# A change to a kernel

A Trainium2 kernel in raw Bass. Each change is traced through the code before it is run; then its result is given, and at the end why.

## The inputs

From the reference program:

~~~python
D_MODEL = 1024
BATCH = 1
SEQ = 256
DEPTH = 1
D_MIX = D_MODEL
NSA_HEADS = 8
NSA_KV_GROUPS = 2
NSA_HEAD_DIM = 64
NSA_HPG = NSA_HEADS // NSA_KV_GROUPS
CMP_BLOCK = 32
CMP_STRIDE = 16
CMP_HIDDEN = 256
SLC_BLOCK = 64
SLC_TOPK = 8
WINDOW = 512
FORCE_SCORE = 1e4
GLA_HEADS = 4
GLA_DK = 64
GLA_DV = 128
GLA_GATE_RANK = 16
GLA_TAU = 16.0
GLA_CHUNK = 64
ROPE_THETA = 500000.0
ROT_DIM = NSA_HEAD_DIM // 4
D_FF = 2816
CONV_W = 3
EPS = 1e-6
Q_BLOCK = 64
NEG = -1e30
NSA_Q_W = NSA_HEADS * NSA_HEAD_DIM
NSA_KV_W = NSA_KV_GROUPS * NSA_HEAD_DIM
GLA_QK_W = GLA_HEADS * GLA_DK
GLA_V_W = GLA_HEADS * GLA_DV
IN_SPLITS = [NSA_Q_W, 6 * NSA_KV_W, 3 * NSA_HEADS, GLA_QK_W, GLA_QK_W, GLA_V_W, GLA_GATE_RANK, GLA_V_W]
D_IN = sum(IN_SPLITS)
GRID_W = 64
D_CONV = 1024
CONV_WIDTH = 3
N_HEADS = 8
N_KV_HEADS = 2
HEAD_DIM = 128
AXIS_DIM = HEAD_DIM // 2
ROPE_THETA_2 = 10000.0
Q_BLOCK_2 = 128
D_Q = N_HEADS * HEAD_DIM
D_KV = N_KV_HEADS * HEAD_DIM
N_GROUPS = 8
EXPERTS_PER_GROUP = 8
def setup_inputs(seed=0):
    out = dict(first_inputs(seed))
    for name, value in second_inputs(seed + 1).items():
        if name != "x":
            out[name + "_2"] = value
    return out
def setup_inputs(seed=0):
    import zlib
    import numpy as np
    out = dict(_drawn_inputs(seed))
    spreads = {}
    factors = {'nsa_q_norm': 3.837,
     'nsa_k_norm': 4.188,
     'cmp_pos_k': 5.382,
     'norm1_g_2': 2.675,
     'q_norm_g_2': 8.0,
     'k_norm_g_2': 8.0,
     'norm2_g_2': 3.097}
    for name, (base, spread) in spreads.items():
        noise = np.random.default_rng([zlib.crc32(name.encode()), seed]).standard_normal(out[name].shape)
        drawn = base * np.exp(spread * noise) if base else spread * noise
        out[name] = __import__('jax').numpy.asarray(drawn.astype(out[name].dtype))
    for name, factor in factors.items():
        out[name] = (out[name] * factor).astype(out[name].dtype)
    return out
~~~

## The kernel

This version passes the check below. Parts that the changes do not touch are left out, as marked.

~~~python
from contextlib import ExitStack
import numpy as np
import concourse.bass as bass
from concourse import mybir
F32 = mybir.dt.float32
I32 = mybir.dt.int32
U32 = mybir.dt.uint32
ALU = mybir.AluOpType
ACT = mybir.ActivationFunctionType
AX = mybir.AxisListType
P = 128
S = 256
D = 1024
KC = D // P
EPS = 1e-6
NEG = -1e30
QH, HD, G = 8, 64, 2
# ... lines 18 to 22 left out
FCH = FF // P
# ... lines 24 to 28 left out
NE, NG, EPG, DE = 64, 8, 8, 512
CAP = 32
ROUNDS = S // CAP
PAIRS = NE // 2
UNITS_PAIR = 6
CONST_COLS = dict(ident=P, slot_iota=CAP, before=P, ones=P, iota64=NE, causal3=3 * P, chunk_mask=P,
# ... lines 35 to 42 left out
def shape_constants():
# ... lines 44 to 56 left out
    put("slot_iota", np.broadcast_to(np.arange(CAP) + 1, (P, CAP)))
# ... lines 58 to 78 left out
U_FFN = len(UNITS)
# ... lines 80 to 84 left out
UNIT = {n: i for i, n in enumerate(UNITS)}
RING = 4
RING_SLOT = ([_u % RING for _u in range(U_FFN)] + [2 + _k % 2 for _k in range(FCH // 2)] + [0, 1, 3]
# ... lines 88 to 96 left out
PROD = {n: i for i, (n, _) in enumerate(PRODUCTS)}
BANKS = [(2 * (_i % 2), 2 * (_i % 2) + 1) for _i in range(len(PRODUCTS))]
# ... lines 99 to 111 left out
SCHEDULE2 += [("turn", 0, 0), ("part", "cb0", 0), ("turn", 1, 0)]
# ... lines 113 to 118 left out
SEVENS = ["gc", "wco", "ga", "wao"]
# ... lines 120 to 126 left out
def two_blocks(nc, t, out):
    with ExitStack() as ctx:
        def sb(name, shape, dt=F32):
            return ctx.enter_context(nc.sbuf_tensor(name, shape, dt))
        def sem(name):
            return ctx.enter_context(nc.semaphore(name))
        ps = ctx.enter_context(nc.psum_tensor("ps", [P, 8, 512], F32))
        arena = sb("arena", [P, 11, 4096])
        h = sb("h", [P, 2, D])
        hT = sb("hT", [P, KC, S])
        consts = sb("consts", [P, N_KEPT])
        gcol = sb("gcol", [P, 4, KC])
        router_w = sb("router_w", [P, KC, NG + NE])
# ... lines 140 to 145 left out
        moe_hid = sb("moe_hid", [P, DE])
# ... lines 147 to 159 left out
        def carve(flat):
            at = [0]
            def take(*shape):
                n = int(np.prod(shape))
                v = flat[:, at[0]:at[0] + n]
                at[0] += n
                assert at[0] <= flat.shape[1]
                if len(shape) == 2:
                    v = v.rearrange("p (a b) -> p a b", a=shape[0])
                elif len(shape) == 3:
# ... lines 170 to 178 left out
        DENSE_AT = {RING_SLOT[UNIT[n]]: at for n, at in (("wao0", 4), ("wao1", 5), ("wo0", 9), ("wo1", 10))}
        def dense_at(slot):
            return arena[:, DENSE_AT[slot], :]
# ... lines 182 to 239 left out
        cc_s, u_s, z_s = b1(4, S), b1(4, S), b1(4, S)
        cbz, o2T = b1(KC, S), b1(KC, S)
        x_sum_0 = b1(2, 4, P)
        xn2 = b1(2, D)
        w_sum_b = b1(4, 512)
        mrg = xn2.rearrange("p a b -> p (a b)").rearrange("p (c s) -> p c s", c=KC)
        def down_at(i):
            place = ((arena[:, 6, :], arena[:, 7, :], flat1[:, 10240:12288], dense_slot("downA"), dense_slot("downB"),
                      dense_slot("downC"))[(0, 0, 1, 1, 2, 3, 3, 4, 4, 5, 5)[i]])
            at = (0, 1, 0, 1, 0, 0, 1, 0, 1, 0, 1)[i] * 2048
            return place[:, at:at + 2048].rearrange("p (a n) -> p a n", a=2)
        x_sums7 = [x_sum_0, z_s.rearrange("p a (b s) -> p (a b) s", s=P).rearrange("p (i c) s -> p i c s", i=2)]
        w_sum_a = xn2.rearrange("p a b -> p (a b)").rearrange("p (c n) -> p c n", c=4)
        r1_, r2_, r3_, r4_ = moe_turned[:, 0, :], moe_turned[:, 1, :], moe_hid[:], moe_y[:]
        m_tok = flat1[:, 0:2 * D].rearrange("p (a n) -> p a n", a=2)
        g_tok = cbz.rearrange("p a b -> p (a b)").rearrange("p (a n) -> p a n", a=2)
        def bank7(g, product):
            return ps[:, 4 * (g % 2) + BANK7[product], :]
        def dense_slot(name):
            return dense_at(RING_SLOT[UNIT[name]])
# ... lines 260 to 265 stand in the diff
        slot, wmat = kept(2, NE), kept(2, NE)
        cmax = kept(1).bitcast(I32)
        m1 = carve(moe_turned.rearrange("p a b -> p (a b)"))
        lg = m1(2, NG + NE)
        g8, e8 = m1(2, 8), m1(2, 8)
        gi8u, ei8u = m1(2, 8).bitcast(U32), m1(2, 8).bitcast(U32)
        gi8, ei8 = m1(2, 8), m1(2, 8)
        gexp, gsum, pg = m1(2, 8), m1(2, 1), m1(2, 1)
        gohb = m1(2, 8)
        elm = m1(2, NE)
        dv, ex, den, rden, w1t, w2t, ngm = (m1(2, 1) for _ in range(7))
        oh1, oh2, assign = (m1(2, NE) for _ in range(3))
        cmax_f = m1(1)
        selw = wgate2[:].rearrange("p (a k s) -> p a k s", a=2, k=2)
        def w_sum(i, j):
            last_up = dense_slot(f"up{NPAIR - 1}")
            return last_up[:, j * 512:(j + 1) * 512] if i % 2 else (moe_turned[:, 0, :], moe_turned[:, 1, :], moe_hid[:])[j]
        u2, u3 = moe_y[:], moe_hid[:]
        silu, hid = moe_hid[64:128, :], moe_hid[0:64, :]
        aT, selwT = moe_turned[:, :, 0:256], moe_turned[:, :, 256:512]
        UP, GT, DN, HT = 4, 5, 6, 7
# ... lines 287 to 295 left out
        moe_loaded = [sem(f"moe_loaded{i}") for i in range(NSLOT)]
# ... lines 297 to 304 left out
        bank_filled, bank_emptied_dve, bank_emptied_act = sem("bank_filled"), sem("bank_emptied_dve"), sem("bank_emptied_act")
        emptied_sem = {"D": bank_emptied_dve, "A": bank_emptied_act}
        ident_in = sem("ident_in")
        cmp_rows_ready, cmp_rows_in = sem("cmp_rows_ready"), sem("cmp_rows_in")
        cmp_bias_ready, gelu_ready, cmp_kv_ready = (sem(n) for n in ("cmp_bias_ready", "gelu_ready", "cmp_kv_ready"))
        gates_ready = sem("gates_ready")
        tile_turned, heads_squared, heads_ms, heads_rms = (sem(n) for n in (
            "tile_turned", "heads_squared", "heads_ms", "heads_rms"))
        TURNED = {n: i + 1 for i, n in enumerate(("prm", "gates", "qk", "hidden", "khat", "kc", "probs"))}
        SQUARED = {n: i + 1 for i, n in enumerate(("k", "q", "gla"))}
        NORMED = {n: i + 1 for i, n in enumerate(("k", "q", "kc", "gla"))}
        roped, qkT_dve, qkT_act = (sem(n) for n in ("roped", "qkT_dve", "qkT_act"))
        ck_roped, kcT_ready = (sem(n) for n in ("ck_roped", "kcT_ready"))
        cmp_scored, cmp_masked, cmp_exp, cmp_scaled, pcT_ready = (sem(n) for n in (
            "cmp_scored", "cmp_masked", "cmp_exp", "cmp_scaled", "pcT_ready"))
        gate_logits, gate_abs, gate_log, cum_ready = (sem(n) for n in ("gate_logits", "gate_abs", "gate_log", "cum_ready"))
        exps_ready, gla_qk_ready, khat_ready, khat_rows = (sem(n) for n in ("exps_ready", "gla_qk_ready", "khat_ready", "khat_rows"))
        att_filled, att_masked, ds_filled, ds_taken, states_ready = (sem(n) for n in (
            "att_filled", "att_masked", "ds_filled", "ds_taken", "states_ready"))
        gla_o, gla_taken, gla_on, gla_turned, gla_oT, sil_ready = (sem(n) for n in (
# ... lines 325 to 335 stand in the diff
            "scores2", "nmx_2", "exp2", "scaled2", "turned2", "pT2", "o2", "o2T_ready"))
        seven_filled, seven_copied, seven_sums, w_sums7_ready, x_sums7_ready = (sem(n) for n in (
            "seven_filled", "seven_copied", "seven_sums", "w_sums7_ready", "x_sums7_ready"))
        sig_ready, merged, m_turned, mrg_ready = (sem(n) for n in ("sig_ready", "merged", "m_turned", "mrg_ready"))
# ... lines 340 to 352 stand in the diff
        def w_in_view(w, c0, n):
            return t[w][:, c0:c0 + n].rearrange("(p c) n -> p c n", c=KC)
        def w_nat_view(w, c0, n):
            return t[w][:, c0:c0 + n].rearrange("(c p) n -> p c n", p=P)
        w_down = t["w_down"].rearrange("(a p) n -> p a n", p=P)
        def unit_loads(name, slot):
            full = dense_at(slot).rearrange("p (c n) -> p c n", c=KC)
            if name[:2] == "up":
                k = int(name[2:])
                up = dense_at(slot).rearrange("p (c g n) -> p c g n", c=KC, g=2)
                return [(up[:, :, g, :], w_in_view("w_up", g * FF + k * 256, 256)) for g in range(2)]
            if name[:4] == "down":
                a = {"downA": 10, "downB": 14, "downC": 18}[name]
                return [(dense_at(slot).rearrange("p (a n) -> p a n", a=4), w_down[:, a:a + 4, :])]
            cols2 = {"q": Q20, "cc": CC0, "cx": CX0, "cb": CB0, "gc": GC0, "ga": GA0}
            if name == "cmp_in":
                return [(full[:, :, 0:256], w_in_view("w_in", KV0, 256)),
                        (full[:, :, 256:272], w_in_view("w_in", GLR0, 16)),
                        (full[:, :, 272:296], w_in_view("w_in", GATE0, 24))]
# ... lines 372 to 374 left out
            if name in ("cmp1k", "cmp1v"):
                src = t["cmp_w1_k" if name == "cmp1k" else "cmp_w1_v"]
                return [(dense_at(slot).rearrange("p (c n) -> p c n", n=256),
                         src.rearrange("(c p) n -> p c n", p=P))]
# ... lines 379 to 383 left out
            src = {"wout": "w_out", "wco": "w_conv_out_2", "wao": "w_attn_out_2", "wo": "w_o_2"}[name[:-1]]
            return [(full, w_nat_view(src, 512 * m, 512))]
# ... lines 386 to 392 left out
        def _(sp):
            for half in range(2):
                sp.dma_start(h_res[:, half, :], t["x"][half * P:(half + 1) * P, :]).then_inc(x_in, 16)
            def released(u):
                return u + 1
            def static_units(lo, hi):
                for u in range(lo, hi):
                    if slot_before(u) is not None:
                        sp.wait_ge(dense_used, released(slot_before(u)))
                    for dst, src in unit_loads(UNITS[u], RING_SLOT[u]):
                        sp.dma_start(dst, src).then_inc(dense_loaded[RING_SLOT[u]], 16)
            sp.dma_start(consts[:, 0:P], t["consts"][:, 0:P]).then_inc(ident_in, 16)
            static_units(0, 1)
            sp.dma_start(consts[:, P:N_KEPT], t["consts"][:, P:N_KEPT]).then_inc(consts_in, 16)
            sp.dma_start(consts_rest, t["consts"][:, N_KEPT:N_CONST]).then_inc(consts_in, 16)
            static_units(1, U_FFN + 3)
            sp.wait_ge(hT_dve, 12)
            sp.wait_ge(hT_act, 12)
            sp.dma_start(arena[:, 6, :].rearrange("p (a n) -> p a n", a=4), w_down[:, 0:4, :]).then_inc(down_loaded, 16)
            static_units(U_FFN + 3, U_FFN + 4)
            sp.dma_start(arena[:, 7, :].rearrange("p (a n) -> p a n", a=4), w_down[:, 4:8, :]).then_inc(down_loaded, 16)
            static_units(U_FFN + 4, U_FFN + 5)
            sp.dma_start(down_at(4), w_down[:, 8:10, :]).then_inc(down_loaded, 16)
            static_units(U_FFN + 5, U_FFN + 6)
            static_units(UNIT["downA"], UNIT["downB"])
            static_units(U_FFN + 6, U_FFN + 7)
# ... lines 419 to 424 stand in the diff
                return sp.dma_start(MOE_SLOTS[slot].rearrange("p (e n) -> p e n", e=2), src.rearrange("e p n -> p e n"))
            def load_whole(slot, k, expert):
                src = t[("w1", "w1", "w3", "w3", "w2", "w2")[k]][expert, :, :]
                return sp.dma_start(MOE_SLOTS[slot], src.rearrange("o p n -> p (o n)"))
            def moe_wait(unit):
                if unit < 3:
                    sp.wait_ge(attn2_done, 1)
                elif unit in (5, 6):
                    sp.wait_ge(m_turned, 4)
                elif unit == NSLOT - 1:
                    sp.wait_ge(gathered, 1)
                elif unit < NSLOT:
# ... lines 437 to 449 stand in the diff
                    load = load_whole(unit % NSLOT, k, slice(2 * pair + k % 2, 2 * pair + k % 2 + 1))
                load.then_inc(moe_loaded[unit % NSLOT], 16)
            sp.wait_ge(slots_ready, 1)
            fullest = nc.sync.value_load(cmax[0:1, 0:1], min_val=0, max_val=S)
            sp.wait_ge(scattered, SCATTERED_FIRST)
            with nc.sync.If(fullest > CAP):
                with nc.sync.Fori(0, (ROUNDS - 1) * PAIRS) as i:
                    g = i % PAIRS
                    sp.wait_ge(y_filled, i + PAIRS)
                    for k in range(UNITS_PAIR):
                        load_whole(k, k, bass.ds(g * 2 + k % 2, 1)).then_inc(over_loaded, 16)
            for half in range(2):
                for n, done in ((0, out_dve), (1, out_act)):
                    sp.wait_ge(done, half + 1)
                    sp.dma_start(out[half * P:(half + 1) * P, n * 512:(n + 1) * 512], h[:, half, n * 512:(n + 1) * 512]
                                 ).then_inc(out_done, 16)
            sp.wait_ge(out_done, 64)
        @block.gpsimd
        def _(pool):
# ... lines 469 to 471 left out
            for i, n in enumerate(("attn_norm", "ffn_norm", "norm1_g_2", "norm2_g_2")):
                pool.dma_start(gcol[:, i, :], t[n].rearrange("o (p c) -> p (o c)", c=KC)).then_inc(gcol_in, 16)
            for dst, src in ((A[0:88, :], cw[0:88, :]), (A[88:104, :], t["pe_k"].rearrange("(a b) n -> a (b n)", b=2)),
# ... lines 475 to 481 left out
                pool.dma_start(dst, src).then_inc(rows_in, 16)
            pool.dma_start(wgate2[0:16, :], t["gla_w_gate2"]).then_inc(small_in, 16)
            for i, n in enumerate(("cmp_w2_k", "cmp_w2_v")):
# ... lines 485 to 492 left out
            for half in range(2):
                for n in range(2):
                    pool.wait_ge(bank_emptied_dve, emptied("D", PROD[f"wo_h{half}"], n))
                    nc.gpsimd.tensor_copy(
                        h[:, half, :].rearrange("p (c n) -> p n c", c=KC)[:, n * 64:(n + 1) * 64, :],
                        h_res[:, half, n * 512:(n + 1) * 512].rearrange("p (n c) -> p n c", c=KC)).then_inc(h_moved, 1)
        GCOL_IN, ROWS_IN, SMALL_IN, GAINS_IN, LATE_IN = 16 * 4, 16 * 9, 16 * 3, 16 * 2, 16 * 4
        @block.tensor
        def _(pe):
            mm = nc.tensor.matmul
            turn = nc.tensor.transpose
            def slot_view(u):
                return dense_at(RING_SLOT[u]).rearrange("p (c n) -> p c n", c=KC)
            def norm_turn(k, src, half):
                view = src.rearrange("p a (n c) -> p a c n", c=KC)
                pe.wait_ge(xn_ready, 2 * k + half + 1)
                for c in range(KC):
                    last = turn(norm_bank(k, c, half), view[:, half, c, :], ident)
# ... lines 511 to 525 left out
            def part(name, xT, rows, q):
# ... lines 527 to 531 left out
                at = BANKS[step][bank]
# ... lines 533 to 536 left out
                if rows:
                    for c in range(4 * (q % 2), 4 * (q % 2) + 4):
                        last = mm(ps[:, at, :], xT[:, c, bank * P:(bank + 1) * P], w[:, c, :],
                                  start=(c == 0), stop=(c == KC - 1))
                else:
                    o = ps[:, at, (q % 2) * S:(q % 2 + 1) * S]
                    for c in range(KC):
                        last = mm(o, w[:, c, q * P:(q + 1) * P], xT[:, c, :], start=(c == 0), stop=(c == KC - 1))
# ... lines 545 to 558 left out
            for i in range(2):
                for c in range(KC):
                    last = mm(ps[:, 0, i * S:(i + 1) * S], w[:, c, i * P:(i + 1) * P], hT[:, c, :],
                              start=(c == 0), stop=(c == KC - 1))
            last.then_inc(bank_filled, 1)
            for c in range(KC):
                r0 = 64 * (c % 2)
                last = mm(ps[r0:r0 + 40, 1, 0:S], w[:, c, 256:296], hT[:, c, :], start=(c < 2), stop=(c >= KC - 2),
# ... lines 567 to 571 left out
            turn(ps[:, 7, 0:122], prm_rows[0:122, 0, :], ident[0:122, 0:122])
            turn(ps[:, 7, 128:249], prm_rows[0:121, 1, :], ident[0:121, 0:121]).then_inc(tile_turned, 1)
# ... lines 574 to 576 left out
            for half in range(2):
                last = turn(ps[:, 6, half * 64:half * 64 + 40], gg[0:40, half * P:(half + 1) * P], ident[0:40, 0:40])
# ... lines 579 to 593 left out
            for j in range(4):
                for half in range(2):
                    turn(ps[:, 4 + j // 2, (j % 2) * S + half * P:(j % 2) * S + (half + 1) * P],
                         zq[:, half, j * P:(j + 1) * P], ident)
            for br in range(2):
                for half in range(2):
                    last = turn(ps[:, 6, br * S + half * P:br * S + (half + 1) * P],
# ... lines 601 to 618 left out
            def scores_of1(k):
                j, br = divmod(k, 2)
                if k:
                    pe.wait_ge(masked1, k)
                for lo, keys, at in ((0, P, 0), (P, S, P)):
                    for g in range(G):
                        r = slice(HD * g, HD * g + HD)
                        last = mm(ps[:, 4 + g, at:at + keys], qT[r, j, lo:lo + P], kT[r, br, 0:keys],
                                  start=True, stop=True)
                last.then_inc(scores1, 1)
            def turn_of1(k):
# ... lines 630 to 633 left out
                for g in range(G):
                    for blk in range(3):
                        last = turn(ps[:, 6 + g, blk * P:(blk + 1) * P], s_buf[:, k % 2, g, blk * P:(blk + 1) * P], ident)
                last.then_inc(turned1, 1)
            def out_of1(k):
                j, br = divmod(k, 2)
# ... lines 640 to 643 left out
                at = (j % 2) * S
                for kb in range(2):
                    for g in range(G):
                        r, vcol = slice(HD * g, HD * g + HD), br * 256 + P + g * HD
                        last = mm(ps[r, 2, at + kb * P:at + S], zkv[:, kb, vcol:vcol + HD],
                                  pT[:, k % 2, g, kb * S:kb * P + S], start=(br == 0 and kb == 0), stop=False,
                                  skip_group_check=True)
                if br == 1:
                    r = slice(64 * (j % 2), 64 * (j % 2) + 64)
                    last = mm(ps[:, 2, at:at + S], vblk[r, :], pcT[r, j // 2, :], start=False, stop=True,
# ... lines 654 to 672 left out
            def gla_out(e):
                r0 = GDK * e
                for n in range(4):
# ... lines 676 to 679 left out
                    for c in (2 * half, 2 * half + 1):
                        if c == 0:
                            continue
# ... lines 683 to 687 left out
            def gla_turn(e):
                for n in range(4):
                    last = turn(ps[:, 3, n * P:(n + 1) * P], ogla[:, (4 * e + n) * P:(4 * e + n + 1) * P], ident)
                last.then_inc(gla_turned, 1)
            def wout(half, n, gla, between=None):
                w = slot_view(UNIT[f"wout{n}"])
                at = BANKS[PROD[f"wout_h{half}"]][n]
                for c in (4, 5, 6, 7) if gla else (0, 2, 1, 3):
                    x = oT_gla[:, c - 4, :] if gla else oT_nsa[:, c, :]
                    last = mm(ps[:, at, :], x[:, half * P:(half + 1) * P], w[:, c, :], start=(c == 4), stop=(c == 3),
# ... lines 698 to 707 left out
            for i in range(2):
                rows = slice(64 * i, 64 * i + CMP_ROWS)
                for m in range(2):
                    last = turn(ps[:, 6 + i, m * 64:m * 64 + CMP_ROWS], cmp_hid[rows, m * P:(m + 1) * P],
# ... lines 712 to 715 left out
            for c in range(2):
                for half in range(2):
                    last = turn(ps[:, 3, half * S + c * P:half * S + (c + 1) * P],
# ... lines 719 to 736 left out
            turn(ps[:, 7, 256:256 + NCMP], ckv[0:NCMP, 0:P], ident[0:NCMP, 0:NCMP]).then_inc(tile_turned, 1)
# ... lines 738 to 761 left out
            for b in range(2):
                for half in range(2):
                    last = turn(ps[:, 6, b * S + half * P:b * S + (half + 1) * P], pc[:, half * S + b * P:half * S + (b + 1) * P],
# ... lines 765 to 816 left out
            def ffn_up(s, loaded, k):
                slot = RING_SLOT[U_FFN + s]
                up = dense_at(slot).rearrange("p (c g n) -> p c g n", c=KC, g=2)
                pe.wait_ge(dense_loaded[slot], loaded)
                for a in range(2):
                    pe.wait_ge(ff_read_act, 2 * (2 * k + a) + 1)
                    pe.wait_ge(ff_read_dve, 2 * (2 * k + a) + 1)
                    for g in range(2):
                        for c in range(KC):
                            last = mm(ps[:, 2 * s + a, g * S:(g + 1) * S], up[:, c, g, a * P:(a + 1) * P], hT[:, c, :],
                                      start=(c == 0), stop=(c == KC - 1))
                    last.then_inc(ff_filled, 1)
                    if a == 0:
                        pe.wait_ge(ff_filled, 2 * k)
# ... lines 831 to 833 left out
            def first_up(a, half):
                up = dense_at(RING_SLOT[u0]).rearrange("p (c g n) -> p c g n", c=KC, g=2)
                for g in range(2):
                    for c in range(KC):
                        last = mm(ps[:, a, g * S + half * P:g * S + (half + 1) * P], up[:, c, g, a * P:(a + 1) * P],
                                  hT[:, c, half * P:(half + 1) * P], start=(c == 0), stop=(c == KC - 1))
                if half:
                    last.then_inc(ff_filled, 1)
            wait_hT(8)
            first_up(0, 0)
# ... lines 844 to 847 left out
            first_up(1, 0)
            wait_hT(12)
            first_up(0, 1)
            first_up(1, 1)
# ... lines 852 to 854 left out
            def wait_down(i):
# ... lines 856 to 861 left out
                if i == 0:
                    pe.wait_ge(ff_act, 2 * NPAIR - 1)
                if i == NPAIR - 1:
                    pe.wait_ge(ff_act, 2 * NPAIR + 1)
# ... lines 866 to 898 left out
            for n, i in enumerate((5, 6, 7, 8, 9, 10, 0, 1, 2, 3, 4)):
# ... lines 900 to 906 left out
            def scores_of(k):
                if k == 0:
                    pe.wait_ge(q2T_dve, 2)
                elif k == 1:
# ... lines 911 to 917 left out
            def attend(k):
                if 1 <= k <= H2:
# ... lines 920 to 923 left out
                    for kb in range(2):
                        for half in range(2):
                            last = turn(ps[:, 6, kb * S + half * P:kb * S + (half + 1) * P],
# ... lines 927 to 941 left out
            for kind, a, q in SCHEDULE2:
# ... lines 943 to 954 left out
                elif kind == "turn":
# ... lines 956 to 959 left out
                    for bank, heads in TURNS2[a]:
                        for n, hh in enumerate(heads):
                            for half in range(2):
                                last = turn(ps[:, bank, n * S + half * P:n * S + (half + 1) * P],
# ... lines 964 to 969 left out
            def seven(g, x, release):
                name = SEVENS[g]
                u0, u1 = UNIT[name + "0"], UNIT[name + "1"]
                w0, w1 = slot_view(u0), slot_view(u1)
# ... lines 974 to 976 left out
                for n, product in enumerate(ORDER7):
# ... lines 978 to 991 left out
                    for c in range(4):
                        lhs = {1: x[:, c, 0:P], 2: x[:, 4 + c, 0:P], 4: x[:, 4 + c, P:S], 5: sums[:, 0, c, :],
                               6: sums[:, 0, c, :], 3: sums[:, 0, c, :], 7: sums[:, 1, c, :]}[product]
                        rhs = {1: w0[:, c, :], 2: w0[:, 4 + c, :], 3: w1[:, 4 + c, :], 4: w1[:, c, :],
# ... lines 996 to 1013 left out
            def turn_m(half, n):
                pe.wait_ge(merged, 5 + [(1, 1), (0, 0), (0, 1), (1, 0)].index((half, n)))
                for c in range(4):
                    last = turn(ps[:, M_BANK[half, n], c * P:(c + 1) * P],
# ... lines 1018 to 1022 left out
            pe.wait_ge(cbz_ready, 4)
# ... lines 1024 to 1028 left out
            def wo(half, n):
# ... lines 1030 to 1032 left out
                for c in range(KC):
# ... lines 1034 to 1037 left out
                    last = mm(ps[:, BANKS[step][n], :], mrg[:, c, half * P:(half + 1) * P], slot_view(u)[:, c, :],
                              start=(c == 0), stop=(c == KC - 1))
                last.then_inc(bank_filled, 1)
            def turn_h(half, n, banks):
                pe.wait_ge(bank_emptied_dve, emptied("D", PROD[f"wo_h{half}"], n))
                for c in range(4):
                    last = turn(ps[:, banks[c // 2], c * P:(c + 1) * P], h_res[:, half, (4 * n + c) * P:(4 * n + c + 1) * P], ident)
                last.then_inc(h_turned, 1)
            def logits(half, n):
# ... lines 1047 to 1052 left out
                for c in range(4 * n, 4 * n + 4):
                    last = mm(ps[:, 6 - half, 0:NG + NE], hT[:, c, half * P:(half + 1) * P], router_w[:, c, :],
                              start=(c == 0), stop=(c == KC - 1))
# ... lines 1056 to 1077 left out
            hview = h.rearrange("p a (c n) -> p a c n", c=KC)
# ... lines 1079 to 1091 left out
            def expert_up(x, units, halved, half, done):
                for c in range(4 * half, 4 * half + 4):
                    for k in range(4):
                        w, at = (units[2 * half + k // 2], (k % 2) * 2048 + (c % 4) * DE) if halved else (units[k], c * DE)
                        last = mm(ps[k * CAP:(k + 1) * CAP, UP, :], x[:, c, (k % 2) * CAP:(k % 2 + 1) * CAP],
                                  w[:, at:at + DE], start=(c == 0), stop=(c == KC - 1))
                last.then_inc(done, 1)
            def turn_pair(done):
                for half in range(2):
                    turn(ps[:, HT, 256 + half * P:256 + (half + 1) * P], selw[:, half, :, :].rearrange("p k s -> p (k s)"),
                         ident)
                rows = hid.rearrange("p (n m) -> p m n", m=4)
                for m in range(4):
                    last = turn(ps[:, HT, m * 64:(m + 1) * 64], rows[:, m, :], ident[0:64, 0:64])
                last.then_inc(done, 1)
            def expert_down(a, units, halved, half, done):
                for m in range(2 * half, 2 * half + 2):
                    for k in range(4):
                        w, at = (units[4 + half], (k % 2) * 2048 + (m % 2) * D) if halved else (units[4 + k % 2], m * D)
                        at += (k // 2) * 512
                        last = mm(ps[k * CAP:(k + 1) * CAP, DN, :], a[:, m * 64 + (k % 2) * CAP:m * 64 + (k % 2 + 1) * CAP],
                                  w[:, at:at + 512], start=(m == 0), stop=(m == 3))
                last.then_inc(done, 1)
            def scatter(sT, done, by_half=False):
                for half in range(2):
                    for n in range(2):
                        rows = slice(64 * n, 64 * n + 64)
                        last = mm(ps[:, 2 * half + n, :], sT[rows, half * P:(half + 1) * P], moe_y[rows, :],
                                  start=False, stop=False, skip_group_check=True)
# ... lines 1121 to 1127 stand in the diff
                gather_first(s, 0)
            mm(ps[:, 7, 0:NE], ones, assign[:, 0, :], start=True, stop=False)
            mm(ps[:, 0, :], ident, h_res[:, 0, 0:512], start=True, stop=False, skip_group_check=True)
            pe.wait_ge(assigned, 2)
            mm(ps[:, 7, 0:NE], before, assign[:, 1, :], start=False, stop=True).then_inc(ranks_ready, 1)
            mm(ps[:, 6, NE:2 * NE], ones, assign[:, 0, :], start=True, stop=False)
            mm(ps[:, 6, NE:2 * NE], ones, assign[:, 1, :], start=False, stop=True).then_inc(ranks_ready, 1)
            mm(ps[:, 1, :], ident, h_res[:, 0, 512:1024], start=True, stop=False, skip_group_check=True)
            pe.wait_ge(sel_ready, 2)
# ... lines 1137 to 1147 stand in the diff
                    elif not half:
                        for k in range(4):
                            wait_unit(UNITS_PAIR * p + k)
# ... lines 1151 to 1157 stand in the diff
                        scatter(selwT[:, (p - 1) % 2, :], scattered)
                if p == 0:
                    for n in range(2):
                        rows = h[:, 1, :].rearrange("p (c n) -> p n c", c=KC)[:, n * 64:(n + 1) * 64, :]
                        mm(ps[:, 2 + n, :], ident, rows, start=True, stop=False, skip_group_check=True)
                    pe.wait_ge(slots_ready, 1)
                if p + 2 < PAIRS:
                    if p % 2 == 0:
                        pe.wait_ge(sel_ready, p // 2 + 3)
                    pe.wait_ge(xg_ready, p + 2)
                    gather_slice(p + 2, GT)
                pe.wait_ge(selw_ready, p + 1)
                pe.wait_ge(hid_ready, p + 1)
                turn_pair(hid_turned)
                pe.wait_ge(aT_ready, p + 1)
                for half in range(2):
                    if halved:
                        wait_unit(UNITS_PAIR * p + 4 + half)
                    elif not half:
                        wait_unit(UNITS_PAIR * p + 4)
                        wait_unit(UNITS_PAIR * p + 5)
# ... lines 1179 to 1182 left out
            with nc.tensor.If(fullest > CAP):
                with nc.tensor.Fori(0, (ROUNDS - 1) * PAIRS) as i:
                    pe.wait_ge(sel_ready, i + SEL_FIRST + 1)
                    for c in range(KC):
# ... lines 1187 to 1191 left out
                    pe.wait_ge(xg_ready, i + PAIRS + 1)
                    expert_up(xg[0], MOE_SLOTS, False, 0, up_half)
                    expert_up(xg[0], MOE_SLOTS, False, 1, up_filled)
# ... lines 1195 to 1197 left out
                    expert_down(aT[:, 0, :], MOE_SLOTS, False, 0, down_half)
                    expert_down(aT[:, 0, :], MOE_SLOTS, False, 1, y_filled)
# ... lines 1200 to 1202 left out
        def _(dve):
# ... lines 1204 to 1345 left out
            def scale_step(k):
                j, br = divmod(k, 2)
# ... lines 1348 to 1350 left out
                w2 = wt.rearrange("p (g a) -> p g a", g=G)
                then(v.tensor_tensor(w2, w2, gates.rearrange("p a (g j b) -> p g a j b", g=G, j=4)[:, :, :, j, 1 + br],
# ... lines 1353 to 1418 left out
            w3 = wtc.rearrange("p (a j g) -> p a j g", a=2, j=4)
            v.tensor_tensor(w3, w3, gates.rearrange("p a (g j b) -> p a j g b", g=G, j=4)[:, :, :, :, 0], ALU.mult)
# ... lines 1421 to 1485 left out
            def ffn_part(k, s, a):
                dve.wait_ge(ff_read_act, 2 * (2 * k + a) + 9)
                for g in range(2):
                    u = ps[:, 2 * s + a, g * S:(g + 1) * S]
                    w0, w1 = taps(2 * k + a + g * FCH)
                    yy = conv_y[:, a, g, :]
                    v.scalar_tensor_tensor(yy[:, 1:S], u[:, 0:S - 1], w1, yy[:, 1:S], ALU.mult, ALU.add
                                           ).then_inc(ffn_chain, 1)
                    dve.wait_ge(ffn_chain, 2 * (2 * k + a) + g + 1)
                    v.scalar_tensor_tensor(yy[:, 2:S], u[:, 0:S - 2], w0, yy[:, 2:S], ALU.mult, ALU.add
                                           ).then_inc(ff_read_dve, 1)
                dve.wait_ge(ff_silu, 2 * k + a + 1)
                dve.wait_ge(ff_read_dve, 2 * (2 * k + a) + 9)
                v.tensor_tensor(act_all[:, bass.ds(2 * k + a, 1), :].rearrange("p o s -> p (o s)"), sil_g[:, a, :],
                                conv_y[:, a, 1, :], ALU.mult).then_inc(ff_act, 1)
            dve.sem_inc(ff_act, 1)
            dve.sem_inc(ff_read_dve, 7)
# ... lines 1503 to 1513 left out
            def sum_rows(lo, hi):
                dve.wait_ge(ff_act, 2 * hi + 1)
# ... lines 1516 to 1522 left out
            def sum_weights(i):
# ... lines 1524 to 1528 left out
                if i == 1:
                    dve.wait_ge(ff_filled, 2 * NPAIR)
# ... lines 1531 to 1602 left out
            def empty2(name, bank):
# ... lines 1604 to 1609 left out
                elif name == "kv2":
                    v.tensor_copy(z2[:, 0, 1024:1280], b[:, 0:256])
                    v.tensor_copy(v2[:, 0, :], b[:, 256:512]).then_inc(bank_emptied_dve, 1)
                elif name[:2] == "cx":
                    dve.wait_ge(bank_emptied_act, emptied("A", PROD["cc%d" % m], bank))
                    if m == 1:
                        dve.wait_ge(conv_mid, 1)
                    v.tensor_tensor(u_s[:, lo:lo + 2, :], two, cc_s[:, lo:lo + 2, :], ALU.mult
                                    ).then_inc(bank_emptied_dve, 1)
                elif name[:2] == "cb":
                    if bank == 0:
                        dve.wait_ge(conv_mid, m + 1)
# ... lines 1622 to 1631 left out
                    if bank == 1:
                        dve.wait_ge(bank_emptied_dve, emptied("D", PROD[name], 1))
                        v.memset(tail[:, 5:6], 0.0).then_inc(cbz_ready, 2)
# ... lines 1635 to 1638 left out
            def columns7(g):
                w0, w1 = (dense_at(RING_SLOT[UNIT[SEVENS[g] + n]]).rearrange("p (c n) -> p c n", c=KC) for n in "01")
                return w0[:, 0:4, :], w1[:, 0:4, :], w0[:, 4:8, :], w1[:, 4:8, :]
# ... lines 1642 to 1723 left out
            for kind, a, q in SCHEDULE2:
# ... lines 1725 to 1734 left out
                elif kind == "turn":
# ... lines 1736 to 1762 left out
            v.tensor_tensor(router_w[:], router_w[:], router_gainT.unsqueeze(2).to_broadcast([P, KC, NG + NE]), ALU.mult)
# ... lines 1764 to 1793 left out
            def slots_half(half):
                dve.wait_ge(assigned, half + 1)
                dve.wait_ge(ranks_ready, half + 1)
                then(v.scalar_tensor_tensor(slot[:, half, :], ps[:, 6 + half, 0:NE], 1.0, assign[:, half, :], ALU.add, ALU.mult))
            iota = const("slot_iota")
            def choose(e0, n, buf, done, halves=(0, 1)):
                for half in halves:
                    for k in range(n):
                        last = v.tensor_scalar(sel[buf][:, half, k * CAP:(k + 1) * CAP], iota, slot[:, half, e0(k)],
# ... lines 1803 to 1806 left out
            def weigh(e0, done):
                for half in range(2):
                    for k in range(2):
                        last = v.tensor_scalar(selw[:, half, :, k * CAP:(k + 1) * CAP], iota.unsqueeze(1).to_broadcast([P, 2, CAP]),
                                               slot[:, half, e0(k)], wmat[:, half, e0(k)], ALU.is_equal, ALU.mult)
# ... lines 1812 to 1821 left out
            choose(quad(0), 4, 0, sel_ready, (0,))
# ... lines 1823 to 1827 left out
            choose(quad(0), 4, 0, sel_ready, (1,))
# ... lines 1829 to 1839 left out
            v.tensor_tensor(xg[0][:, 4:8, :], ps[:, 3, :].rearrange("p (c s) -> p c s", c=4),
                            gcol[:, 3, 4:8].unsqueeze(2).to_broadcast([P, 4, P]), ALU.mult).then_inc(xg_ready, 1)
            choose(quad(1), 4, 1, sel_ready)
# ... lines 1843 to 1851 left out
            for p in range(PAIRS):
                if p % 2 == 0 and p + 4 < PAIRS:
                    dve.wait_ge(gathered, p + 2)
                    choose(quad(p // 2 + 2), 4, p // 2 % 2, sel_ready)
                weigh(lambda k: slice(2 * p + k, 2 * p + k + 1), selw_ready)
                dve.wait_ge(silu_ready, p + 1)
                v.tensor_tensor(hid, silu, ps[64:128, UP, :], ALU.mult).then_inc(hid_ready, 1)
# ... lines 1859 to 1862 left out
            with nc.vector.If(fullest > CAP):
                dve.wait_ge(scattered, SCATTERED_FIRST)
                with nc.vector.Fori(0, (ROUNDS - 1)) as r:
                    v.tensor_scalar(slot, slot, -float(CAP), None, ALU.add).then_inc(over_slot, 1)
                    dve.wait_ge(over_slot, r + 1)
                    v.memset(tail[:, 9:10], 0.0)
                    with nc.vector.Fori(0, PAIRS) as g:
                        i = r * PAIRS + g
                        choose(lambda k: bass.ds(g * 2 + k, 1), 2, 0, sel_ready)
                        weigh(lambda k: bass.ds(g * 2 + k, 1), selw_ready)
                        dve.wait_ge(gathered, i + PAIRS + 1)
                        v.tensor_tensor(xg[0][:, :, 0:64], ps[:, GT, :].rearrange("p (c s) -> p c s", c=KC),
                                        gcol[:, 3, :].unsqueeze(2).to_broadcast([P, KC, 64]), ALU.mult).then_inc(xg_ready, 1)
                        dve.wait_ge(silu_ready, i + PAIRS + 1)
                        dve.wait_ge(selw_ready, i + PAIRS + 1)
                        v.tensor_tensor(hid, silu, ps[64:128, UP, :], ALU.mult).then_inc(hid_ready, 1)
# ... lines 1879 to 1888 left out
        def _(act):
# ... lines 1890 to 1974 left out
            def take_out(j):
                act.wait_ge(o1, 2 * j + 2)
                r0, at = HD * (j % 2), (j % 2) * S
                for g in range(G):
                    last = a_(oT_nsa[r0:r0 + HD, j // 2 + 2 * g, :], ps[HD * g:HD * g + HD, 2, at:at + S], ACT.Copy)
# ... lines 1980 to 2035 left out
            def ffn_step(k, s):
                for a in range(2):
                    act.wait_ge(ff_filled, 2 * k + a + 1)
                    act.wait_ge(ff_act, 2 * k + 1)
                    for g in range(2):
                        c = 2 * k + a + g * FCH
                        a_(conv_y[:, a, g, :], ps[:, 2 * s + a, g * S:(g + 1) * S], ACT.Identity,
                           scale=prm[:, 1, bass.ds(c, 1)], bias=prm[:, 1, bass.ds(c + 44, 1)]
                           ).then_inc(ff_read_act, 1)
                    act.wait_ge(ff_read_dve, 2 * (2 * k + a) + 8)
                    a_(sil_g[:, a, :], conv_y[:, a, 0, :], ACT.Silu).then_inc(ff_silu, 1)
            act.sem_inc(ff_read_act, 7)
# ... lines 2048 to 2061 left out
            def empty2(name, bank):
# ... lines 2063 to 2066 left out
                elif name == "kv2":
                    a_(z2[:, 1, 1024:1280], b[:, 0:256], ACT.Copy)
                    a_(v2[:, 1, :], b[:, 256:512], ACT.Copy).then_inc(bank_emptied_act, 1)
                elif name[:2] == "cc":
# ... lines 2071 to 2074 left out
            for kind, a, q in SCHEDULE2:
                if kind == "part":
# ... lines 2077 to 2085 left out
                    if a[:2] == "cx" and q == 3:
                        m = int(a[-1])
                        act.wait_ge(bank_emptied_dve, emptied("D", PROD[a], 1))
                        if m == 1:
                            act.wait_ge(cbz_ready, 2)
# ... lines 2091 to 2093 left out
                        last.then_inc(conv_mid, 1)
                elif kind == "turn":
                    for n, (bank, heads) in enumerate(TURNS2[a]):
# ... lines 2097 to 2131 left out
            for k, (half, n, bank) in enumerate(((0, 0, 0), (1, 1, 1), (0, 1, 4), (1, 0, 7))):
# ... lines 2133 to 2156 left out
            def take_slice(s, bank):
                act.wait_ge(gathered, s + 1)
                for i in range(4):
                    c = 4 * (s % 2) + i
                    last = a_(xg[s // 2 % 2][:, c, :], ps[:, bank, i * P:(i + 1) * P], ACT.Copy, scale=gcol[:, 3, c:c + 1])
                last.then_inc(xg_ready, 1)
# ... lines 2163 to 2165 left out
            for p in range(PAIRS):
                act.wait_ge(up_filled, p + 1)
                a_(silu, ps[0:64, UP, :], ACT.Silu).then_inc(silu_ready, 1)
                if p + 2 < PAIRS:
                    act.wait_ge(xg_ready, p + 2)
                    take_slice(p + 2, GT)
            with nc.scalar.If(fullest > CAP):
                with nc.scalar.Fori(0, (ROUNDS - 1) * PAIRS) as i:
                    act.wait_ge(up_filled, i + PAIRS + 1)
                    a_(silu, ps[0:64, UP, :], ACT.Silu).then_inc(silu_ready, 1)
# ... lines 2176 to 2179 left out
SHAPES = {
# ... lines 2181 to 2187 left out
    "w1_2": (NE, P, KC * DE), "w3_2": (NE, P, KC * DE), "w2_2": (NE, P, (DE // P) * D),
}
ALIAS = {"cmp_pos_k": "pe_k", "cmp_pos_v": "pe_v", "gla_b_gate": "b_gate", "w1_2": "w1", "w3_2": "w3", "w2_2": "w2"}
# ... lines 2191 to 2204 left out
~~~

## The check

Each version is built for the chip and then run in the instruction-level simulator with its race detector on. The run must end, and the outputs must be finite and agree with the reference within bounds. A version can fail by a data race, a semaphore race, a deadlock, NaN or inf, wrong values, a read of memory that it has not written, or a refusal by the build. The simulator fills memory that was never written with NaN and refuses most reads of bytes that still belong to an earlier tile.

## Change 1, to the kernel above

~~~diff
--- before.py
+++ after.py
@@ -260,6 +260,8 @@
         MOE_SLOTS = [arena[:, i, :] for i in (0, 1, 2, 4, 5, 6, 7, 9, 10, 8, 3)]
         NSLOT = len(MOE_SLOTS)
         HALVED = (0, PAIRS - 1)
+        def moe_count(slot, turn):
+            return 16 * turn + ((48 if turn == 1 else 64) if slot == 0 else 16 if slot < 4 else 0)
         xg = [hT[:, :, b * P:(b + 1) * P] for b in range(2)]
         sel = [sel_first, router_w[:].rearrange("p c n -> p (c n)")[:, 0:2 * P].rearrange("p (a s) -> p a s", a=2)]
         kept = carve(route)
@@ -325,11 +327,11 @@
             "gla_o", "gla_taken", "gla_on", "gla_turned", "gla_oT", "sil_ready"))
         scores1, masked1, exp1, scaled1, turned1, pT_act, pT_dve, o1, oT1 = (sem(n) for n in (
             "scores1", "masked1", "exp1", "scaled1", "turned1", "pT_act", "pT_dve", "o1", "oT1"))
-        ff_filled, ff_read_act, ff_read_dve, ff_gated, ff_silu, ff_act = (sem(n) for n in (
-            "ff_filled", "ff_read_act", "ff_read_dve", "ff_gated", "ff_silu", "ff_act"))
+        ff_filled, ff_read_act, ff_read_dve, ff_silu, ff_act = (sem(n) for n in (
+            "ff_filled", "ff_read_act", "ff_read_dve", "ff_silu", "ff_act"))
         ff_down, ffn_chain, down_loaded = sem("ff_down"), sem("ffn_chain"), sem("down_loaded")
         x_sums, w_sums, w_sums_used = sem("x_sums"), sem("w_sums"), sem("w_sums_used")
-        cc_ready, conv_in, conv_mid, cbz_ready = (sem(n) for n in ("cc_ready", "conv_in", "conv_mid", "cbz_ready"))
+        conv_mid, cbz_ready = sem("conv_mid"), sem("cbz_ready")
         sq2_ready, ms2_ready, rms2_ready, roped2, turned_q2, q2T_dve, q2T_act = (sem(n) for n in (
             "sq2_ready", "ms2_ready", "rms2_ready", "roped2", "turned_q2", "q2T_dve", "q2T_act"))
         scores2, nmx_2, exp2, scaled2, turned2, pT2, o2, o2T_ready = (sem(n) for n in (
@@ -340,13 +342,14 @@
         h_turned, h_moved = sem("h_turned"), sem("h_moved")
         logits_ready, top_diff, grp_exp, top_exp = (sem(n) for n in ("logits_ready", "top_diff", "grp_exp", "top_exp"))
         assigned, ranks_ready, slots_ready = sem("assigned"), sem("ranks_ready"), sem("slots_ready")
-        acc_ready, sel_ready, selw_ready = sem("acc_ready"), sem("sel_ready"), sem("selw_ready")
+        sel_ready, selw_ready = sem("sel_ready"), sem("selw_ready")
         gathered, xg_ready = sem("gathered"), sem("xg_ready")
         up_half, down_half = sem("up_half"), sem("down_half")
         up_filled, silu_ready, hid_ready, hid_turned, aT_ready = (sem(n) for n in (
             "up_filled", "silu_ready", "hid_ready", "hid_turned", "aT_ready"))
         y_filled, y_ready, scattered = sem("y_filled"), sem("y_ready"), sem("scattered")
         over_slot, over_loaded = sem("over_slot"), sem("over_loaded")
+        quarter_used = sem("quarter_used")
         SEL_FIRST, SCATTERED_FIRST = PAIRS // 2 + 1, PAIRS + 1
         out_dve, out_act = sem("out_dve"), sem("out_act")
         block = ctx.enter_context(nc.Block())
@@ -419,6 +422,17 @@
             static_units(UNIT["downB"], UNIT["downC"])
             static_units(U_FFN + 7, UNIT["downA"])
             static_units(UNIT["downC"], len(UNITS))
+            def load_quarter(slot, k):
+                for n, name in enumerate(("w1", "w3")):
+                    src = t[name][0:2, :, k * 2 * DE:(k + 1) * 2 * DE]
+                    if k == 0:
+                        for c in range(2):
+                            at = (4 * c + 2 * n) * DE
+                            sp.dma_start(slot[:, at:at + 2 * DE].rearrange("p (e n) -> p e n", e=2),
+                                         src[:, :, c * DE:(c + 1) * DE].rearrange("e p n -> p e n")).then_inc(moe_loaded[k], 16)
+                    else:
+                        sp.dma_start(slot[:, n * 4 * DE:(n + 1) * 4 * DE].rearrange("p (e n) -> p e n", e=2),
+                                     src.rearrange("e p n -> p e n")).then_inc(moe_loaded[k], 16)
             def load_half(slot, pair, k):
                 lo = (0, 0, 2048, 2048, 0, 2048)[k]
                 src = t[("w1", "w3", "w1", "w3", "w2", "w2")[k]][2 * pair:2 * pair + 2, :, lo:lo + 2048]
@@ -437,13 +451,24 @@
                     sp.wait_ge(dense_used, released(UNIT[{3: "wao0", 4: "wao1", 7: "wo0", 8: "wo1", 9: "wo1"}[unit]]))
                 else:
                     pair, k = divmod(unit - NSLOT, UNITS_PAIR)
-                    if pair in HALVED:
+                    if pair == 0 and k < 3:
+                        sp.wait_ge(quarter_used, (2, 3, 4)[k])
+                    elif pair in HALVED:
                         sp.wait_ge((up_half, up_half, up_filled, up_filled, down_half, y_filled)[k], pair + 1)
                     else:
                         sp.wait_ge((up_filled, up_filled, up_filled, up_filled, y_filled, y_filled)[k], pair + 1)
             for unit in range(PAIRS * UNITS_PAIR):
+                pair, k = divmod(unit, UNITS_PAIR)
+                if unit == NSLOT:
+                    sp.wait_ge(quarter_used, 1)
+                    sp.dma_start(MOE_SLOTS[0][:, 0:2048], t["w2"][3, :, 0:2048]).then_inc(moe_loaded[0], 16)
+                    moe_wait(unit)
+                    sp.dma_start(MOE_SLOTS[0][:, 2048:4096], t["w2"][3, :, 2048:4096]).then_inc(moe_loaded[0], 16)
+                    continue
                 moe_wait(unit)
-                pair, k = divmod(unit, UNITS_PAIR)
+                if unit < 4:
+                    load_quarter(MOE_SLOTS[unit], unit)
+                    continue
                 if pair in HALVED:
                     load = load_half(unit % NSLOT, pair, k)
                 else:
@@ -1121,7 +1146,7 @@
                     if half or by_half:
                         last.then_inc(done, 1)
             def wait_unit(unit):
-                pe.wait_ge(moe_loaded[unit % NSLOT], 16 * (unit // NSLOT + 1))
+                pe.wait_ge(moe_loaded[unit % NSLOT], moe_count(unit % NSLOT, unit // NSLOT + 1))
             pe.wait_ge(sel_ready, 1)
             pe.wait_ge(h_moved, 2)
             for s in range(2):
@@ -1137,11 +1162,26 @@
             pe.wait_ge(h_moved, 4)
             for s in range(2):
                 gather_first(s, 1)
+            def first_up():
+                for c in range(KC):
+                    if c % 2 == 0:
+                        wait_unit(c // 2)
+                    w = MOE_SLOTS[c // 2]
+                    for k in range(4):
+                        at = ((c % 2) * 4 + k if c < 2 else k * 2 + c % 2) * DE
+                        last = mm(ps[k * CAP:(k + 1) * CAP, UP, :], xg[0][:, c, (k % 2) * CAP:(k % 2 + 1) * CAP],
+                                  w[:, at:at + DE], start=(c == 0), stop=(c == KC - 1))
+                    if c in (0, 1, 3, 5):
+                        last.then_inc(quarter_used, 1)
+                last.then_inc(up_filled, 1)
             for p in range(PAIRS):
                 units = [MOE_SLOTS[(UNITS_PAIR * p + k) % NSLOT] for k in range(UNITS_PAIR)]
                 halved = p in HALVED
                 x = xg[p // 2 % 2][:, :, (p % 2) * 64:(p % 2 + 1) * 64]
-                for half in range(2):
+                if p == 0:
+                    pe.wait_ge(xg_ready, 2)
+                    first_up()
+                for half in range(2 if p else 0):
                     if halved:
                         wait_unit(UNITS_PAIR * p + 2 * half)
                         wait_unit(UNITS_PAIR * p + 2 * half + 1)
@@ -1151,7 +1191,7 @@
                     if p and not half:
                         pe.wait_ge(hid_ready, p)
                     if p % 2 == 0:
-                        pe.wait_ge(xg_ready, p + 1 + half if p else 2)
+                        pe.wait_ge(xg_ready, p + 1 + half)
                     expert_up(x, units, halved, half, (up_half, up_filled)[half])
                     if p and half == (p < PAIRS - 1):
                         pe.wait_ge(y_ready, p)
~~~

### Trace

**1. The hunks in order.**
- `moe_count(slot, turn)` is new: it gives the threshold for `moe_loaded`.
- The names `ff_gated`, `cc_ready`, `conv_in` and `acc_ready` go; `quarter_used` comes.
- SP gains `load_quarter`, which fills MOE slots 0 to 3 for pair 0.
- `moe_wait` sends reuse of slots 0, 1, 2 to `quarter_used` 2, 3, 4. Unit 11 is split into two DMAs, and units 0 to 3 use quarters.
- `wait_unit` uses `moe_count`.
- PE gains a no-argument `first_up`, which replaces both halves of `expert_up` at p = 0 (bank UP = 4).
- The `xg_ready` expression in the half loop loses its p = 0 case.

**2. Do the quarter bytes land where the matmuls read?** `w1` is `(NE, P, KC * DE)`, so with DE = 512 quarter k is columns 1024k to 1024k+1023, which is c = 2k and 2k+1.

For k = 0 the destination is `at = (4 * c + 2 * n) * DE`, `p (e n)` with n = 512. Hence c = 0 holds w1e0, w1e1, w3e0, w3e1 at 0, 512, 1024, 1536, and c = 1 holds the same from 2048. The reader uses `((c % 2) * 4 + k) * DE`: k = 0..3 at c = 0 gives 0, 512, 1024, 1536, and c = 1 starts at 2048. With k%2 the expert and k//2 the matrix, these agree.

For k = 1..3 the writer puts matrix n at 2048n, expert e at 1024e, column chunk c%2 at 512. The reader's `(k * 2 + c % 2) * DE` for k = 3, c = 5 is 7·512 = 3584 = 2048 + 1024 + 512, which is w3, expert 1, odd chunk. Slot c//2 = 2 holds c = 4, 5. The layout matches, and every slot is filled in all 4096 columns.

**3. Are the operands the same as before?** Old pair 0 had x = `xg[0][:, :, 0:64]` with columns `(k % 2) * CAP`. The new code reads `xg[0][:, c, (k % 2) * CAP:...]`, the same columns. The output rows `k * CAP` in bank UP, `start=(c == 0)` and `stop=(c == KC - 1)` are those of `expert_up`. The four groups sit in four different quadrants, which the PSUM rules of the Trainium skill call independent. Accumulation still runs c = 0..7, so the values do not move.

**4. Counts on `moe_loaded`.** Slot 0, first turn: four DMAs of 16 = 64; `moe_count(0, 1)` = 16 + 48 = 64. Unit 11 adds two DMAs: 96; `moe_count(0, 2)` = 32 + 64 = 96. Unit 22 adds one: 112; turn 3 gives 48 + 64 = 112. The last turn is 18 at most (191 // 11 + 1), with the same constant step of 16.

Slots 1 to 3: two DMAs = 32 = 16 + 16; unit 12 makes 48 = 32 + 16. Slots 4 and above: 16 per turn, unchanged.

Could a partial completion meet a wait? The Trainium skill warns that DMAs in flight on one semaphore can fill a count early. Here 64 needs all four DMAs, since unit 11's are issued only after `quarter_used` reaches 1, and PE raises that after its own wait for 64. At 96 all six must be complete. Unit 22 follows `y_filled` ≥ 2, hence after PE waited for 96. No other increments can stand in.

**5. Reuse of slot 0.** Unit 11 is `pair, k` = (1, 5), which `load_whole` would have filled from w2 of expert 2·1 + 1 = 3. The new code writes `t["w2"][3, :, 0:2048]` and `[3, :, 2048:4096]`: the same bytes.

The first half overwrites columns 0:2048 after `quarter_used` ≥ 1. That increment sits on the last matmul of c = 0, the only reader of those columns, while c = 1 reads 2048:4096. The second half follows `moe_wait(11)`: divmod(0, 6) = (0, 0), so `quarter_used` ≥ 2, after c = 1. The Trainium skill says matmuls complete in program order and that an increment on one fires on its completion, so the k = 0..2 matmuls are covered too.

**6. Reuse of slots 1 to 5.** Increments come at c = 0, 1, 3, 5, giving 1, 2, 3, 4. Unit 12 (slot 1, chunks 2, 3) waits for 3, after c = 3. Unit 13 (slot 2, chunks 4, 5) waits for 4, after c = 5. Unit 14 (slot 3, chunks 6, 7) has k = 3, and the `HALVED` tuple gives `up_filled` ≥ 1, raised by the last matmul of c = 7. Units 15 and 16 keep `down_half` and `y_filled`. No overwrite precedes its reader.

**7. Lost increments: does anything wait for `up_half` from pair 0?** `expert_up` no longer runs at p = 0, so `up_half` is one lower afterwards. The printed waits on it are in `moe_wait`, for `HALVED` pairs with k = 0, 1. Pair 0 is diverted for k < 3. Pair 31 would need unit − 11 ≥ 186, while the largest is 191 − 11 = 180, pair 30. So that arm is never reached. The overflow loop passes `up_half` only as an increment; its waits in 1187–1191 and 1195–1197 are left out.

**8. Waits removed at p = 0.** The loop `range(2 if p else 0)` drops the `wait_unit` calls for units 0 to 3, which `first_up` issues at c = 0, 2, 4, 6, and `xg_ready` 2, which now stands before it. `hid_ready` and `y_ready` are guarded by `p`. At p = 2 the expression gives 3 and 4, as before. At p = 1, `hid_ready` ≥ 1 still protects bank 4.

**9. Deadlock?** SP issues units 0 to 10 before it waits on `quarter_used`. Unit 10's `gathered` wait is untouched and precedes `first_up` on PE. `first_up` needs `xg_ready` 2 and units 0 to 3 only. Units 4 and 5 are also issued early. SP then passes at c = 0, 1, 3, 5 and 7 in turn. No cycle.

**10. Names and build.** `first_up(a, half)` already exists in the PE function, but its printed calls, `first_up(0, 0)` to `first_up(1, 1)`, run during tracing before the redefinition, so they bind the old one. Four semaphores go and one comes. No printed line uses the four removed names; the left-out lines cannot be searched. The new DMA patterns are three-dimensional with 128 partitions first and contiguous runs, as in `load_half`. Nothing illegal is visible.

**11. Weighing.** The riskiest new access is the early write of w2[3] into columns 0:2048 of slot 0 while pair 0 still multiplies. It is closed by `if c in (0, 1, 3, 5): last.then_inc(quarter_used, 1)` together with the c-major layout of quarter 0. Counts, layouts and waits agree. What remains is a left-out use of a removed name or of `up_half`. The forecast is that the version passes.

Verdict before the run: it passes the check (chance of passing: 90 in 100).

### Result

The version passed the check.

## Why change 1 passed

A near version failed with a semaphore race:

~~~text
SemaphoreRace: PE (I-2272) waits for semaphore $250 quarter_in >= 64, which can be met by SP (I-158) (incremented it to 16), SP (I-159) (incremented it to 32), SP (I-160) (incremented it to 48), SP (I-161) (incremented it to 64) and also by SP (I-166) (incremented it to 112), SP (I-167) (incremented it to 128), SP (I-169) (incremented it to 144), SP (I-170) (incremented it to 160): on hardware the wait may pass after either.
~~~

From that version to this one:

~~~diff
--- before.py
+++ after.py
@@ -261,4 +261,6 @@
         NSLOT = len(MOE_SLOTS)
         HALVED = (0, PAIRS - 1)
+        def moe_count(slot, turn):
+            return 16 * turn + ((48 if turn == 1 else 64) if slot == 0 else 16 if slot < 4 else 0)
         xg = [hT[:, :, b * P:(b + 1) * P] for b in range(2)]
         sel = [sel_first, router_w[:].rearrange("p c n -> p (c n)")[:, 0:2 * P].rearrange("p (a s) -> p a s", a=2)]
@@ -348,5 +350,5 @@
         y_filled, y_ready, scattered = sem("y_filled"), sem("y_ready"), sem("scattered")
         over_slot, over_loaded = sem("over_slot"), sem("over_loaded")
-        quarter_in, quarter_used = sem("quarter_in"), sem("quarter_used")
+        quarter_used = sem("quarter_used")
         SEL_FIRST, SCATTERED_FIRST = PAIRS // 2 + 1, PAIRS + 1
         out_dve, out_act = sem("out_dve"), sem("out_act")
@@ -428,8 +430,8 @@
                             at = (4 * c + 2 * n) * DE
                             sp.dma_start(slot[:, at:at + 2 * DE].rearrange("p (e n) -> p e n", e=2),
-                                         src[:, :, c * DE:(c + 1) * DE].rearrange("e p n -> p e n")).then_inc(quarter_in, 16)
+                                         src[:, :, c * DE:(c + 1) * DE].rearrange("e p n -> p e n")).then_inc(moe_loaded[k], 16)
                     else:
                         sp.dma_start(slot[:, n * 4 * DE:(n + 1) * 4 * DE].rearrange("p (e n) -> p e n", e=2),
-                                     src.rearrange("e p n -> p e n")).then_inc(quarter_in, 16)
+                                     src.rearrange("e p n -> p e n")).then_inc(moe_loaded[k], 16)
             def load_half(slot, pair, k):
                 lo = (0, 0, 2048, 2048, 0, 2048)[k]
@@ -460,7 +462,7 @@
                 if unit == NSLOT:
                     sp.wait_ge(quarter_used, 1)
-                    sp.dma_start(MOE_SLOTS[0][:, 0:2048], t["w2"][3, :, 0:2048]).then_inc(quarter_in, 16)
+                    sp.dma_start(MOE_SLOTS[0][:, 0:2048], t["w2"][3, :, 0:2048]).then_inc(moe_loaded[0], 16)
                     moe_wait(unit)
-                    sp.dma_start(MOE_SLOTS[0][:, 2048:4096], t["w2"][3, :, 2048:4096]).then_inc(quarter_in, 16)
+                    sp.dma_start(MOE_SLOTS[0][:, 2048:4096], t["w2"][3, :, 2048:4096]).then_inc(moe_loaded[0], 16)
                     continue
                 moe_wait(unit)
@@ -1145,11 +1147,5 @@
                         last.then_inc(done, 1)
             def wait_unit(unit):
-                slot = unit % NSLOT
-                if unit < 4:
-                    pe.wait_ge(quarter_in, 64 + 32 * unit)
-                elif unit == NSLOT:
-                    pe.wait_ge(quarter_in, 160 + 32)
-                else:
-                    pe.wait_ge(moe_loaded[slot], 16 * (unit // NSLOT + 1 - (slot < 4) - (slot == 0)))
+                pe.wait_ge(moe_loaded[unit % NSLOT], moe_count(unit % NSLOT, unit // NSLOT + 1))
             pe.wait_ge(sel_ready, 1)
             pe.wait_ge(h_moved, 2)
~~~

The easiest place to break was the completion count for the first quarters. Units 0 to 3 can issue ten DMAs before PE has used any of them.

In the near version all ten incremented `quarter_in`, and PE waited with `pe.wait_ge(quarter_in, 64 + 32 * unit)`, which is 64 for unit 0. The message says that wait can be met by SP I-158 to I-161 (16 to 64) and also by I-166, I-167, I-169 and I-170 (112 to 160). The latter are likely units 2 and 3. The first matmuls could then read slot 0 before its bytes had landed.

The Trainium skill's DMA page gives the rule: DMAs in flight on one semaphore can fill a count early, and each in-flight slot needs its own semaphore. The message agrees.

This version increments `moe_loaded[k]`, and `moe_count` gives 64 for slot 0 and 32 for slots 1 to 3, exactly the sum of that slot's own DMAs. The next DMAs on each semaphore wait for use: `sp.wait_ge(quarter_used, 1)` precedes unit 11's first half, PE raises `quarter_used` only after passing its 64 wait, and units 12 and 13 wait for 3 and 4, unit 14 for `up_filled`. So no other increment can fill a first-turn count.

The trace in hindsight. The forecast was right. Step 4 decided it: it quoted the shared-semaphore hazard and showed that 64 needs all four DMAs of slot 0; step 6 supplies the matching order for slots 1 to 3.

Step 10 has one false phrase, "The new DMA patterns are three-dimensional": the two unit 11 halves, `MOE_SLOTS[0][:, 0:2048]` from `t["w2"][3, :, 0:2048]` and its partner, are two-dimensional.

Steps 7 and 10 left doubts over left-out uses of `up_half` and of the four removed names. The pass settles that the build needs none of those names and that the simulated run met no lost `up_half` count. It does not show whether that run entered the overflow loop, and nothing about the chip follows.

To carry over. When one transfer is split into several DMAs, check that each wait threshold equals the sum of every increment on that semaphore up to the last one it counts, and that later DMAs on it start only after the wait has passed or after the increments it counts have landed; do not share one semaphore among slots still in flight when a wait counts only some of them.
